# A change to a kernel

A Trainium2 kernel in Tile for eight cores. Each change is traced through the code before it is run; then its result is given, and at the end why.

## The inputs

From the reference program:

~~~python
D_MODEL = 1024
BATCH = 1
SEQ = 1024
DEPTH = 2
GRID_W = 64
CTX_LEN = 256
HEAD_DIM = 64
SWA_HEADS = 6
SWA_KV_HEADS = 2
WINDOW = 128
GLB_HEADS = 6
GLB_KV_HEADS = 2
MLA_HEADS = 4
MLA_NOPE_DIM = 64
MLA_ROPE_DIM = 32
MLA_V_DIM = 64
MLA_Q_RANK = 256
MLA_KV_RANK = 128
MIX_WIDTH = (SWA_HEADS + GLB_HEADS) * HEAD_DIM + MLA_HEADS * MLA_V_DIM
BLOCK = 128
ROPE_THETA = 10000.0
N_EXPERTS = 16
N_GROUPS = 4
EXPERTS_PER_GROUP = N_EXPERTS // N_GROUPS
TOPK_GROUPS = 1
GROUP_SCORE_TOPK = 2
TOP_K = 2
D_EXPERT = 512
D_SHARED = 512
MOE_BLOCK = 128
EPS = 1e-6
NEG_INF = -1e30
IN_SPLIT_SIZES = (SWA_HEADS * HEAD_DIM, SWA_KV_HEADS * HEAD_DIM, SWA_KV_HEADS * HEAD_DIM,
                  GLB_HEADS * HEAD_DIM, GLB_KV_HEADS * HEAD_DIM, GLB_KV_HEADS * HEAD_DIM,
                  MLA_Q_RANK, MLA_KV_RANK, MLA_ROPE_DIM)
IN_WIDTH = sum(IN_SPLIT_SIZES)
IN_SPLIT_POINTS = tuple(int(p) for p in np.cumsum(IN_SPLIT_SIZES)[:-1])
_drawn_inputs = setup_float32
def setup_float32(seed: int = 0) -> dict:
    key = jax.random.key(0)
    ks = jax.random.split(key, 26)
    L, D, E = DEPTH, D_MODEL, N_EXPERTS
    def nrm(k, shape, s):
        return jax.random.normal(k, shape, jnp.float32) * s
    return {
        "x": nrm(ks[0], (BATCH, SEQ, D), 1.0),
        "c": nrm(ks[1], (BATCH, D), 1.0),
        "ctx": nrm(ks[2], (BATCH, CTX_LEN, D), 1.0),
        "c_ctx": nrm(ks[3], (D,), 1.0),
        "w_mod": nrm(ks[4], (L, D, 6 * D), 0.5 * D ** -0.5),
        "b_mod": nrm(ks[5], (L, 6 * D), 0.02),
        "norm_mix_g": 1.0 + nrm(ks[6], (L, D), 0.1),
        "norm_ffn_g": 1.0 + nrm(ks[7], (L, D), 0.1),
        "w_in": nrm(ks[8], (L, D, IN_WIDTH), D ** -0.5),
        "w_out": nrm(ks[9], (L, MIX_WIDTH, D), MIX_WIDTH ** -0.5),
        "swa_sink": nrm(ks[10], (L, SWA_HEADS), 0.5),
        "glb_q_gain": 1.0 + nrm(ks[11], (L, HEAD_DIM), 0.1),
        "glb_k_gain": 1.0 + nrm(ks[12], (L, HEAD_DIM), 0.1),
        "mla_q_gain": 1.0 + nrm(ks[13], (L, MLA_Q_RANK), 0.1),
        "mla_w_uq": nrm(ks[14], (L, MLA_Q_RANK, MLA_HEADS * (MLA_NOPE_DIM + MLA_ROPE_DIM)), MLA_Q_RANK ** -0.5),
        "mla_kv_gain": 1.0 + nrm(ks[15], (L, MLA_KV_RANK), 0.1),
        "mla_w_ukv": nrm(ks[16], (L, MLA_KV_RANK, MLA_HEADS * (MLA_NOPE_DIM + MLA_V_DIM)), MLA_KV_RANK ** -0.5),
        "router_w": nrm(ks[17], (D, E), D ** -0.5),
        "router_bias": nrm(ks[18], (E,), 0.01),
        "exp_w_gate": nrm(ks[19], (L, E, D, D_EXPERT), D ** -0.5),
        "exp_w_up": nrm(ks[20], (L, E, D, D_EXPERT), D ** -0.5),
        "exp_w_down": nrm(ks[21], (L, E, D_EXPERT, D), D_EXPERT ** -0.5),
        "shr_w_gate": nrm(ks[22], (L, D, D_SHARED), D ** -0.5),
        "shr_w_up": nrm(ks[23], (L, D, D_SHARED), D ** -0.5),
        "shr_w_down": nrm(ks[24], (L, D_SHARED, D), D_SHARED ** -0.5),
        "final_norm_g": 1.0 + nrm(ks[25], (D,), 0.1),
    }
def setup_float32(seed=0):
    import zlib
    import numpy as np
    out = dict(_drawn_inputs(seed))
    spreads = {}
    factors = {'swa_sink': 8.0, 'glb_q_gain': 5.028, 'glb_k_gain': 6.778, 'mla_q_gain': 4.125}
    for name, (base, spread) in spreads.items():
        noise = np.random.default_rng([zlib.crc32(name.encode()), seed]).standard_normal(out[name].shape)
        drawn = base * np.exp(spread * noise) if base else spread * noise
        out[name] = __import__('jax').numpy.asarray(drawn.astype(out[name].dtype))
    for name, factor in factors.items():
        out[name] = (out[name] * factor).astype(out[name].dtype)
    return out
def setup_inputs():
    return {k: jnp.asarray(v).astype(jnp.bfloat16) for k, v in setup_float32(0).items()}
~~~

## The kernel

This version passes the check below. Parts that the changes do not touch are left out, as marked.

~~~python
import numpy as np
import concourse.bass as bass
import concourse.tile as tile
from concourse import mybir
F32 = mybir.dt.float32
F16 = mybir.dt.float16
BF16 = mybir.dt.bfloat16
I32 = mybir.dt.int32
U32 = mybir.dt.uint32
AF = mybir.ActivationFunctionType
ALU = mybir.AluOpType
AX = mybir.AxisListType
G8 = [list(range(8))]
CAP = 64
# ... lines 15 to 24 left out
def _constants():
# ... lines 26 to 37 left out
    for r in range(8):
# ... lines 39 to 64 left out
        mask[r, :, 256:384] = prev.T
        mask[r, :, 384:512] = nxt.T
# ... lines 67 to 69 left out
def kernel(tc, ins, outs):
    nc = tc.nc
    V, S, P, T = nc.vector, nc.scalar, nc.gpsimd, nc.tensor
# ... lines 73 to 77 left out
    def mm(o, l, r, start, stop, tp=None):
        T.matmul(o, lhsT=l, rhs=r, start=start, stop=stop, skip_group_check=True,
                 **({"tile_position": tp} if tp is not None else {}))
    def bc(ap, axis, n):
        a = ap.unsqueeze(axis)
        shp = list(a.shape)
        shp[axis] = n
        return a.to_broadcast(shp)
# ... lines 86 to 100 left out
    with es:
# ... lines 102 to 104 left out
        big = es.enter_context(tc.sbuf_pool(name="big", bufs=1))
# ... lines 106 to 121 left out
        wm0 = big.tile([128, 8, 1024], BF16, name="wm0", tag="bigA")
# ... lines 123 to 139 left out
        id16, ltri, ones16, iota1 = k16[:, 0:128], k16[:, 128:256], k16[:, 256:384], k16[:, 384:448]
        grp16, exp16 = k16[:, 448:464], k16[:, 464:480]
        idb = cp.tile([128, 128], BF16, name="idb")
        V.tensor_copy(idb[:], id16)
# ... lines 144 to 220 left out
        def mod_vec(pm, l):
            msend = cp.tile([128, 6, 2], F32, name=f"msend{l}")
            bv = colv[:, vofs["b"] + 6 * l:vofs["b"] + 6 * l + 6]
            d = V.tensor_tensor(msend[:], pm[:], bc(bv, 2, 2), ALU.add)
# ... lines 225 to 228 left out
        def mod_coef(l):
# ... lines 230 to 235 left out
            V.scalar_tensor_tensor(a1[:], mv[:, 8:16, :], 1.0, bc(nmg, 2, 2), ALU.add, ALU.mult)
            V.scalar_tensor_tensor(a2[:], mv[:, 32:40, :], 1.0, bc(nfg, 2, 2), ALU.add, ALU.mult)
            V.tensor_scalar(m5[:], mv[:, 40:48, :], 0.5, None, ALU.mult)
            return a1, mv[:, 0:8, :], mv[:, 16:24, :], a2, mv[:, 24:32, :], m5
        with tc.psum_pool(name="ps0", bufs=2) as ps:
            pv = ps.tile([128, 64], BF16, name="pv")
            T.transpose(pv[:], vecA[:], idb[0:64, 0:64])
# ... lines 243 to 247 left out
            for hh in range(2):
                px = ps.tile([128, 4, 128], BF16, name="px")
                for c in range(4):
                    T.transpose(px[:, c, :], xin[:, (hh * 4 + c) * 128:(hh * 4 + c + 1) * 128], idb[:])
                V.tensor_copy(xT[:, hh * 4:hh * 4 + 4, 0:128], px[:])
            pc = ps.tile([128, 8, 32], BF16, name="pc")
            for c in range(8):
                T.transpose(pc[:, c, :], cin[:, c * 128:(c + 1) * 128], idb[0:32, 0:32])
# ... lines 256 to 263 left out
            gated(T.transpose(pv[:], vecB[:], idb[0:64, 0:64]))
# ... lines 265 to 288 left out
        def newton_rsqrt(ms, w, tag=""):
            yi = npl.tile([128, w], I32, name="nwi" + tag)
            tt = npl.tile([128, w], F32, name="nwt" + tag)
            V.tensor_scalar(yi[:], ms.bitcast(I32), -0.5, float(0x5F3759DF), ALU.mult, ALU.add)
# ... lines 293 to 316 left out
        def norm_mod(ps, a, b, n, ex, tag="pn"):
            if ex is None:
                rs = sumsq(ps, n, tag)
                t = npl.tile([128, 8, 160], F32, name="nt")
                for hh in range(2):
                    V.tensor_tensor(t[:, hh * 4:hh * 4 + 4, 0:n], xT[:, hh * 4:hh * 4 + 4, 0:n], bc(rs[:, 0:n], 1, 4), ALU.mult)
# ... lines 323 to 335 left out
            for q in range(4):
                o = slice(2 * q, 2 * q + 2)
                V.tensor_tensor(t[:, o, 0:n], t[:, o, 0:n], bc(rs[:, 0:n], 1, 2), ALU.mult)
# ... lines 339 to 356 left out
        for pr in range(2):
            for hf in range(2):
                P.tensor_copy(gw[:, :, hf, pr, :], gv[:, :, hf, 1 - pr, :])
# ... lines 360 to 374 left out
        for l in range(2):
# ... lines 376 to 380 left out
            vxt = big.tile([128, 18, 4, 65], F16, name="VX", tag="bigA")
# ... lines 382 to 399 left out
            with cc as cc, tc.psum_pool(name=f"psq{l}", bufs=1) as ps:
# ... lines 401 to 439 left out
                V.tensor_reduce(sums[:, 0:8], h8(sqt[:]), AX.X, ALU.add)
                V.tensor_scalar(st[:, 0:8], sums[:, 0:8], 1.0 / 64, EPS, ALU.mult, ALU.add)
                swap_copy(xgs[:], qa[1][:], 16)
                for o, i, tab in ((ta, qa[1][:], CT), (tb, xgs[:], ST)):
                    V.tensor_tensor(o[:, 0:6, :], h8(i)[:, 0:6, :], bc(tab[:, 0, :], 1, 6), ALU.mult)
                    V.tensor_tensor(o[:, 6:8, :], h8(i)[:, 6:8, :], bc(tab[:, 1, :], 1, 2), ALU.mult)
# ... lines 446 to 450 left out
                V.tensor_tensor(tc_[:], h8(xs[:]), bc(rope16[:, 0:64], 1, 8), ALU.mult)
                V.tensor_tensor(td[:], h8(xss[:]), bc(rope16[:, 64:128], 1, 8), ALU.mult)
# ... lines 453 to 462 left out
                V.tensor_tensor(gr[:], ta[:], bc(rst[:, 0:8], 2, 64), ALU.mult)
                gate[0] = S.activation(cq[:], qc[:], AF.Square)
                lat = tmp.tile([128, 384], F16, name="lat")
                gated(S.activation(lat[:, 256:384], qa[3][:, 0:128], AF.Copy, scale=rst[:, 9:10]))
                gated(S.activation(lat[:, 0:256], qa[2][:, 256:512], AF.Copy, scale=rst[:, 8:9]))
# ... lines 468 to 480 left out
                V.tensor_reduce(sums[:, 10:18], h8(cq[:]), AX.X, ALU.add)
                c2 = tmp.tile([128, 1], F32, name="c2")
                V.tensor_reduce(c2[64:96, :], sums[64:96, 14:18], AX.X, ALU.add)
                V.tensor_reduce(c2[96:128, :], sums[96:128, 10:12], AX.X, ALU.add)
# ... lines 485 to 489 left out
                V.tensor_tensor(h8(cn[:]), h8(qc[:]), bc(rsc[:, 0:8], 2, 64), ALU.mult)
# ... lines 491 to 496 left out
                for h in (6, 7, 0, 1, 2, 3, 4, 5):
                    T.transpose(pt2[:, h, :], sr[:, h, :], id16)
                V.tensor_scalar(KO[0:64, 0:2, 0:128], pt2[:, 6:8, :], 0.125, None, ALU.mult)
                pt = ps.tile([64, 8, 128], F16, name="pt", tag="pt", bufs=2)
                for h in (6, 7, 0, 1, 2, 3, 4, 5):
                    T.transpose(pt[:, h, :], gr[:, h, :], id16)
# ... lines 503 to 509 left out
                for c in (6, 7, 0, 1, 2, 3, 4, 5):
                    T.transpose(pt3[:, c, :] if c < 6 else ptk[:, c - 6, :], cn[:, 64 * c:64 * c + 64], id16)
# ... lines 512 to 519 left out
                T.transpose(pl[:, 2, :], lat[:, 256:384], id16)
                T.transpose(pl[64:96, 3, :], krr[:], id16, tile_position=(0, 64))
                for k in range(2):
                    T.transpose(pl[:, k, :], lat[:, 128 * k:128 * k + 128], id16)
# ... lines 524 to 526 left out
                V.tensor_copy(KMO[64:96, :, 0:128], bc(pl[64:96, 3, :], 1, 4))
                V.tensor_copy(KMO[64:96, :, 128:160], bc(p4[0:32, 2, 3, :], 1, 4))
# ... lines 529 to 545 left out
                hold = big.tile([128, 8192], F16, name="hold", tag="bigB")
# ... lines 547 to 559 left out
                pw = ps.tile([128, 256], F32, name="pw", tag="pt", bufs=2)
                mm(pw[:].rearrange("p (h d) -> p h d", h=4), KLT[:, 0:128], ukv4[:, :, 64:128], True, True)
                S.copy(vx[:, 4:8, :], pw[:].rearrange("p (h d) -> p h d", h=4))
# ... lines 563 to 568 left out
            nctx = 0 if last else 1
# ... lines 570 to 587 left out
            def stage1(ps, G):
# ... lines 589 to 597 left out
                for h in range(nh):
                    q = QM[:, h, 0:128] if mla else Q[:, qv, h * 128:(h + 1) * 128]
                    kch = kc[0:kd, h if mla else g, :]
                    for part in range(nparts):
# ... lines 602 to 619 left out
                        V.tensor_reduce(pmax[:, h, part:part + 1], s[:, 0:w], AX.X, ALU.max)
                        yield
                with nc.allow_low_precision(reason="row max rounded to f16"):
                    V.tensor_reduce(nmx[:, hb:hb + nh], pmax[:, 0:nh, 0:nparts], AX.X, ALU.max, negate=True)
# ... lines 624 to 628 left out
                if nctx:
# ... lines 630 to 633 left out
                    with nc.allow_low_precision(reason="row max rounded to f16"):
                        V.tensor_reduce(nmc[0:ncp, g:g + 1], s[0:ncp, 0:256], AX.X, ALU.max, negate=True)
# ... lines 636 to 641 left out
                if mla:
                    for h in range(4):
                        mm(pr[96:97, 128 * h:128 * h + 128], nmx[:, hb + h:hb + h + 1], id16, h == 0, True, (0, 96))
                    S.copy(QM[96:97, :, 0:128], pr[96:97, :].rearrange("p (h t) -> p h t", h=4))
                    if nctx:
                        pr2 = ps.tile([128, 512], F32, name="pr2", tag="sm", bufs=3)
                        mm(pr2[96:97, 0:128], nmc[:, g:g + 1], id16, True, True, (0, 96))
                        S.copy(QM[96:97, :, 128:160], pr2[96:97, 0:128].rearrange("p (h t) -> p h t", h=4))
                else:
                    for h in range(3):
                        mm(pr[64:65, 128 * h:128 * h + 128], nmx[:, hb + h:hb + h + 1], id16, h == 0, True, (0, 64))
                    nq = 384
                    if nctx:
                        mm(pr[64:65, 384:480], nmc[0:96, g:g + 1], id16[0:96, 0:96], False, True, (0, 64))
# ... lines 656 to 658 left out
            def stage2(ps, G):
# ... lines 660 to 673 left out
                if mla and nctx:
                    pairs += [[("m", 0)], [("m", 1)]]
                pend = []
                def flush():
                    pe, pair = pend.pop(0)
                    for i, (kind, bi) in enumerate(pair):
                        if kind == "m":
                            for h in range(4):
                                pv(pe[:, i, :], 32 * h, 32, vals("c", bi, h), 260, 32 * h)
                            continue
                        for h in range(nh):
                            rhs = vals(kind, bi, h)
                            pv(pe[:, i, :], 128 * h, 128, rhs, 65 * h)
                            if nctx and kind == "c" and not mla:
                                pv(pe[:, i, :], 384 + 32 * h, 32, rhs, 260, 32 * h)
                for pair in pairs:
                    stt = ps.tile([128, 1, 512], F32, name="stt", tag="stt", bufs=3)
                    w = 512 if mla else (480 if pair[0][0] == "c" and nctx else 384)
                    for i, (kind, bi) in enumerate(pair):
# ... lines 693 to 700 left out
                        else:
# ... lines 702 to 708 left out
                            if swa and kind == "x" and bi != 1:
                                mo = 256 if bi == 0 else 384
                                mm(stt[:, i, 0:384].rearrange("p (h t) -> p h t", h=3), idb[:],
                                   bc(maskt[:, mo:mo + 128], 1, 3), False, True)
# ... lines 713 to 730 left out
                V.tensor_tensor(OX[:, hb:hb + nh, :], ov[:, :, 0:64], bc(den[:, 0:nh], 2, 64), ALU.mult)
                if nctx:
# ... lines 733 to 740 left out
            def mla_queries(ps):
# ... lines 742 to 747 left out
                if nctx:
# ... lines 749 to 755 left out
                P.tensor_tensor(q1[:], qm[:, :, 64:96], bc(rC8, 1, 4), ALU.mult)
# ... lines 757 to 759 left out
                for a_ in range(2):
                    for b_ in range(2):
                        P.tensor_tensor(q25[:, :, a_, b_, :], qv5[:, :, a_, 1 - b_, :], bc(s85[:, a_, b_, :], 1, 4), ALU.mult)
# ... lines 763 to 766 left out
                for h in range(4):
                    T.transpose(ptq[0:96, h, :], qm[:, h, :], id16)
                    if nctx:
                        T.transpose(ptq[0:96, 4 + h, 0:32], qmc[:, h, :], id16[0:32, 0:32])
                S.copy(QM[0:96, :, 0:128], ptq[0:96, 0:4, :])
                if nctx:
                    S.copy(QM[0:96, :, 128:160], ptq[0:96, 4:8, 0:32])
                yield
            with tc.psum_pool(name=f"psa{l}", bufs=1) as ps, tc.manual_schedule(engines={mybir.EngineType.PE}):
# ... lines 776 to 778 left out
                n = 160 if nctx else 128
# ... lines 780 to 782 left out
                def turn_out(ks, groups, tag):
                    pt_ = ps.tile([128, 1024], F16, name="po", tag=tag, bufs=3)
                    for i, k in enumerate(ks):
                        T.transpose(pt_[:, 128 * i:128 * i + 128], oxf[:, 128 * k:128 * k + 128], id16)
                    for g in groups if nctx else ():
                        ncp = 128 if g == 4 else 96
                        T.transpose(pt_[0:64, 512 + 96 * g:512 + 96 * g + ncp], OC[0:ncp, g, :], id16[0:ncp, 0:ncp])
# ... lines 790 to 796 left out
                    if nctx:
# ... lines 798 to 837 left out
                mq = mla_queries(ps)
                i1, i2, ahead = 0, 0, 0
                while i2 < 5:
                    if i1 == 5 and i2 >= gate3 and s3 is not None:
                        r3 = next(s3, "end")
                        if r3 == "end":
                            s3 = None
                        else:
                            gate3 = max(gate3, r3)
                    if mq is not None and (i1 or ahead > 3):
                        if next(mq, "end") == "end":
                            mq = None
                    if i1 < 5:
                        assert i1 < 3 or mq is None
                        if next(s1[i1], "end") == "end":
                            i1 += 1
                            ahead = 0
                        else:
                            ahead += 1
                    for _ in range(2):
                        if i2 < 5 and (i2 < i1 - 1 or (i2 == i1 - 1 and (ahead >= 2 or i1 == 5))):
                            if next(s2[i2], "end") == "end":
                                i2 += 1
                if s3 is not None:
                    next(s3, None)
                    next(s3, None)
                turn_out((1, 2), (1,), "stt")
                while s3 is not None and next(s3, "end") != "end":
                    pass
                for c in range(8):
                    outp(c, (1, 2))
                for c in range(8):
                    py = acc[c // 3][:, c % 3, :]
                    if c in (3, 4, 5):
                        xm = tmp.tile([128, 160], F32, name="xm", tag=f"xm{c}")
                    for v in range(nctx + 1):
                        o_ = slice(0, 128) if v == 0 else slice(128, 160)
                        if c in (3, 4, 5):
                            S.activation(xm[:, o_], py[:, o_], AF.Copy, scale=m2[:, c, v:v + 1])
                            P.tensor_tensor(xT[:, c, o_], xT[:, c, o_], xm[:, o_], ALU.add)
                        else:
                            V.scalar_tensor_tensor(xT[:, c, o_], py[:, o_], m2[:, c, v:v + 1], xT[:, c, o_], ALU.mult, ALU.add)
            dump(f"xa{l}", xT[:])
            tms.close()
            sg, su, sd = shw
            eg, eu = egu
            tms = ExitStack()
            tmp = tms.enter_context(tc.sbuf_pool(name=f"tM{l}", bufs=1))
            if l == 0:
                wm1 = tmp.tile([128, 7168], F16, name="wm1", tag="ay")[:, 0:6144].bitcast(BF16).rearrange("p (k n) -> p k n", k=8)
                load(wm1, ins["w_mod"][1], 2)
            ed = load_ed(l)
            h2 = tmp.tile([128, 1024], F16, name="h2")
            h2c = tmp.tile([128, 1024], F16, name="h2c")
            SEL = tmp.tile([128, 2, 16, 64], F16, name="SEL")
            WT = tmp.tile([128, 8, 160], F16, name="WT")
            sact = tmp.tile([128, 4, 160], F16, name="sact")
            nv = 2 if nctx else 1
            M = tmp.tile([128, 2, 16], F16, name="M")
            GT = tmp.tile([128, 2, 16], F16, name="GT")
            rv = tmp.tile([128, 2, 16], F16, name="rv")
            cnt = tmp.tile([1, 16], F32, name="cnt")
            call = tmp.tile([1, 8, 16], F32, name="call")
            cmx = tmp.tile([1, 1], I32, name="cmx")
            wmx = tmp.tile([1, 16], F32, name="wmx")
# ... lines 903 to 908 stand in the diff
            def select(r):
                for v in range(nv):
                    pp = 128 if v == 0 else 32
                    E_ = V
                    if r:
                        V.tensor_scalar(rv[0:pp, v, :], rv[0:pp, v, :], -float(CAP), None, ALU.add)
                    for h in range(2):
                        E_.tensor_tensor(SEL[0:pp, v, h::2, :], bc(iota1[0:pp, :], 1, 8), bc(rv[0:pp, v, 8 * h:8 * h + 8], 2, 64), ALU.is_equal)
            def silu_mul(pg, pu, o, w, j):
                th_ = gl[j % 2]
                S.activation(th_[:, 0:w], pg[:, 0:w], AF.Tanh, scale=0.5)
                V.scalar_tensor_tensor(th_[:, 0:w], th_[:, 0:w], 1.0, pg[:, 0:w], ALU.add, ALU.mult)
                V.tensor_tensor(o, th_[:, 0:w], pu[:, 0:w], ALU.mult)
            def v8(ap):
                return ap.rearrange("p (r s) -> p r s", r=8)
            def glu_shared(ps, j):
                pg = ps.tile([128, 2, 256], F32, name="pg", tag=f"gx{j % 3}")
                for i, w_ in enumerate((sg, su)):
# ... lines 927 to 932 stand in the diff
                norm_mod(ps, a2, b2, n, ex2, "gx3")
                if nctx:
                    P.memset(h2c[:], 0.0)
                    P.memset(SEL[:, 1], 0.0)
                pl = ps.tile([128, 2, 16], F32, name="plg", tag="pnf")
                if nctx:
                    plc = ps.tile([32, 16], F32, name="plc", tag="gx3")
                for k in range(8):
# ... lines 941 to 946 stand in the diff
                S.activation(ex[:, 0, :], pl[:, 0, :], AF.Exp, scale=-1.0)
                if nctx:
                    S.activation(ex[0:32, 1, :], plc[:], AF.Exp, scale=-1.0)
                scr = tmp.tile([128, 2, 16], F32, name="scr")
                bi = tmp.tile([128, 2, 16], F32, name="bi")
                V.tensor_scalar(scr[:, 0:nv], ex[:, 0:nv], 1.0, None, ALU.add)
                V.reciprocal(scr[:, 0:nv], scr[:, 0:nv])
                V.tensor_tensor(bi[:, 0:nv], scr[:, 0:nv], bc(rbias[:], 1, nv), ALU.add)
                b4 = bi[:, 0:nv].rearrange("p v (g a b) -> p (v g) a b", g=4, a=2)
                sums2 = tmp.tile([128, 8, 6], F32, name="sums2")
                for o_, (x0, x1) in enumerate((((0, 0), (0, 1)), ((1, 0), (1, 1)), ((0, 0), (1, 0)), ((0, 1), (1, 1)), ((0, 0), (1, 1)), ((0, 1), (1, 0)))):
                    V.tensor_tensor(sums2[:, 0:4 * nv, o_], b4[:, :, x0[0], x0[1]], b4[:, :, x1[0], x1[1]], ALU.add)
                m1 = tmp.tile([128, 2, 8], F32, name="m1")
                V.memset(m1[:], -3e38)
                V.tensor_reduce(m1[:, 0:nv, 0:4], sums2[:, 0:4 * nv].rearrange("p (v g) o -> p v g o", g=4), AX.X, ALU.max)
                mx8 = tmp.tile([128, 2, 8], F32, name="mx8")
                gi8 = tmp.tile([128, 2, 8], U32, name="gi8")
                my8 = tmp.tile([128, 2, 8], F32, name="my8")
                ei8 = tmp.tile([128, 2, 8], U32, name="ei8")
                for v in range(nv):
                    V.max(mx8[:, v], m1[:, v])
                for v in range(nv):
                    V.max_index(gi8[:, v], mx8[:, v], m1[:, v])
                ne = tmp.tile([128, 2, 16], F32, name="ne")
                V.tensor_tensor(ne[:, 0:nv], bc(grp16, 1, nv), gi8[:, 0:nv, 0:1].to_broadcast([128, nv, 16]), ALU.not_equal)
                V.scalar_tensor_tensor(bi[:, 0:nv], ne[:, 0:nv], -2e30, bi[:, 0:nv], ALU.mult, ALU.add)
                for v in range(nv):
                    V.max(my8[:, v], bi[:, v])
                for v in range(nv):
                    V.max_index(ei8[:, v], my8[:, v], bi[:, v])
                kk = tmp.tile([128, 2, 2, 16], F16, name="kk")
                V.tensor_tensor(kk[:, 0:nv], bc(bc(exp16, 1, 2), 1, nv), bc(ei8[:, 0:nv, 0:2], 3, 16), ALU.is_equal)
                V.tensor_tensor(M[:, 0:nv], kk[:, 0:nv, 0], kk[:, 0:nv, 1], ALU.add)
                if l == 0:
                    pm = ps.tile([128, 6, 2], F32, name="pm", tag="y", bufs=3)
                for hh in range(2):
                    p2 = ps.tile([128, 4, 128], F16, name="p2", tag="y", bufs=3)
                    for c in range(4):
                        T.transpose(p2[:, c, :], hT[:, 4 * hh + c, 0:128], id16)
                    S.copy(h2[:, 512 * hh:512 * hh + 512], p2[:].rearrange("p c t -> p (c t)"))
                    if l == 0:
                        mod_mm(pm, wm1, range(3 * hh, 3 * hh + 3))
                if nctx:
                    p3 = ps.tile([32, 8, 128], F16, name="p3", tag="y", bufs=3)
                    for c in range(8):
                        T.transpose(p3[:, c, :], hT[:, c, 128:160], id16)
                    S.copy(h2c[0:32, :], p3[:].rearrange("p c t -> p (c t)"))
                if l == 0:
                    mod_vec(pm, 1)
                glu_shared(ps, 0)
                if not nctx:
                    glu_shared(ps, 1)
                pk = ps.tile([128, 2, 16], F32, name="pk", tag="pnf")
                mm(pk[:, 0, :], ltri, M[:, 0, :], True, True)
                if nctx:
                    pkc = ps.tile([32, 16], F32, name="pkc", tag="gx3")
                    mm(pkc[:], ones16[:, 0:32], M[:, 0, :], True, False)
                    mm(pkc[:], ltri[0:32, 0:32], M[0:32, 1, :], False, True)
                V.memset(rv[:], 0.0)
                V.scalar_tensor_tensor(rv[:, 0, :], pk[:, 0, :], 1.0, M[:, 0, :], ALU.add, ALU.mult)
                if nctx:
                    V.scalar_tensor_tensor(rv[0:32, 1, :], pkc[:], 1.0, M[0:32, 1, :], ALU.add, ALU.mult)
                pcn = ps.tile([1, 16], F32, name="pcn", tag="y", bufs=3)
                mm(pcn[:], ones16[:, 0:1], M[:, 0, :], True, not nctx)
# ... lines 1011 to 1019 stand in the diff
                V.reciprocal(sm_[:, 0:nv], sm_[:, 0:nv])
                V.tensor_tensor(GT[:, 0:nv], scr[:, 0:nv], bc(sm_[:, 0:nv], 2, 16), ALU.mult)
            dump(f"M{l}", M[:])
            dump(f"h2{l}", hT[:])
            dump(f"GT{l}", GT[:])
            gather(call[:], cnt[:], ("repeat", "R p n -> S p R n"))
            px_done = []
# ... lines 1027 to 1039 stand in the diff
                                if nctx:
                                    mm(px[:], h2c[:, 128 * c:128 * c + 128],
                                       SEL[:, 1, 8 * hf:8 * hf + 8, :].rearrange("p e s -> p (e s)"), False, True)
                                ev = evac(Xs[:, c, 512 * hf:512 * hf + 512], px[:])
                        px_done.append(ev)
                        incs.append(cc.remote_dma_broadcast_einops(
                            Xr[:, c0:c1], Xs[:, c0:c1, :].rearrange("p c (s x) -> p c s x", s=8),
                            remote_sem=cc.sems[q], rearrange="R p c S x -> S p c R x"))
                    for q, (c0, c1) in enumerate(parts):
                        cc.wait_inc(cc.sems[q], incs[q], acquire=[Xr[:, c0:c1]])
                return Xr
            parts = ((0, 4), (4, 6), (6, 8))
            def glu_mm(gx, e, j, Xr, regs, c0, c1):
                for t_, w_ in ((gx[2 * (j % 2)], eg[e]), (gx[2 * (j % 2) + 1], eu[e])):
                    for k in range(c0, c1):
                        o_, r_ = v8(t_[:]), Xr[:, k, :, 64 * e:64 * e + 64]
                        if regs is not None:
                            o_, r_ = o_.shape_from_register(regs[1]), r_.shape_from_register(regs[0])
                        mm(o_, w_[:, k, 128 * j:128 * j + 128], r_, k == 0, k == 7)
            def glu_act(gx, e, j, regs):
                pg, pu, o = gx[2 * (j % 2)], gx[2 * (j % 2) + 1], act[e][:, j, :]
                if regs is None:
                    silu_mul(pg, pu, o, 512, j)
                    return
                th_, gc, uc = gl[j % 2][:], gl[2][:], gl[3][:]
                def on(r, ap):
                    return v8(ap).shape_from_register(r)
                S.activation(on(regs[4], th_), on(regs[4], pg[:]), AF.Tanh, scale=0.5)
                S.activation(on(regs[4], gc), on(regs[4], pg[:]), AF.Copy)
                S.activation(on(regs[4], uc), on(regs[4], pu[:]), AF.Copy)
                V.scalar_tensor_tensor(th_, th_, 1.0, gc, ALU.add, ALU.mult)
                V.tensor_tensor(o, th_, uc, ALU.mult)
            def add_x(c, py):
                V.scalar_tensor_tensor(xT[:, c, 0:128], py[:, 0:128], m5[:, c, 0:1], xT[:, c, 0:128], ALU.mult, ALU.add)
                if nctx:
                    V.scalar_tensor_tensor(xT[:, c, 128:160], py[:, 128:160], m5[:, c, 1:2], xT[:, c, 128:160], ALU.mult, ALU.add)
            def shared(ps):
                for c in range(8):
                    py = ps.tile([128, 512], F32, name="py", tag="y", bufs=3)
                    for k in range(4):
                        mm(py[:, 0:n], sd[:, k, 128 * c:128 * c + 128], sact[:, k, 0:n], k == 0, k == 3)
                    if c % 2 == 0:
                        add_x(c, py)
                        continue
                    xm = tmp.tile([128, 160], F32, name="xm", tag="xm")
                    for v in range(nctx + 1):
                        o_ = slice(0, 128) if v == 0 else slice(128, 160)
                        S.activation(xm[:, o_], py[:, o_], AF.Copy, scale=m5[:, c, v:v + 1])
                    P.tensor_tensor(xT[:, c, 0:n], xT[:, c, 0:n], xm[:, 0:n], ALU.add)
            def widths():
                regs = []
                for e in range(2):
                    val = nc.values_load(wid[0:1, e:e + 1], engines=[mybir.EngineType.PE, mybir.EngineType.DVE, mybir.EngineType.Activation], min_val=1, max_val=CAP)
                    rs_ = [T.shape_register(2 * e), T.shape_register(2 * e + 1), V.shape_register(2 * e), V.shape_register(2 * e + 1), S.shape_register(e)]
                    T.move_shape(rs_[0:2], [[(128, 8), (1, val)], [(64, 8), (1, val)]])
                    V.move_shape(rs_[2:4], [[(64, 8), (1, val)], [(128, 8), (1, val)]])
                    S.move_shape(rs_[4:5], [[(64, 8), (1, val)]])
                    regs.append(rs_)
                return regs
            def weigh():
                for v in range(nv):
                    pp = 128 if v == 0 else 32
                    for h in range(2):
                        P.tensor_tensor(SEL[0:pp, v, h::2, :], SEL[0:pp, v, h::2, :], bc(GT[0:pp, v, 8 * h:8 * h + 8], 2, 64), ALU.mult)
            def weights(ps):
                for q in range(2):
                    pw = ps.tile([128, 4, 160], F16, name="pw", tag="y", bufs=3)
                    for i in range(4):
                        r = 4 * q + i
                        T.transpose(pw[:, i, 0:128], SEL[:, 0, 2 * r:2 * r + 2, :].rearrange("p e s -> p (e s)"), id16)
                        if nctx:
                            T.transpose(pw[:, i, 128:160], SEL[0:32, 1, 2 * r:2 * r + 2, :].rearrange("p e s -> p (e s)"), id16[0:32, 0:32])
                    V.tensor_copy(WT[:, 4 * q:4 * q + 4, 0:n], pw[:, :, 0:n])
            def glu(ps, Xr, gx, regs):
                for j in range(2):
                    glu_mm(gx, 0, j, Xr, regs[0], *parts[0])
                for c0, c1 in parts[1:]:
                    for j in range(2):
                        glu_mm(gx, 0, j, Xr, regs[0], c0, c1)
                for j in range(2):
                    glu_act(gx, 0, j, regs[0])
                weights(ps)
                for e, j in ((0, 2), (0, 3), (1, 0), (1, 1), (1, 2), (1, 3)):
                    glu_mm(gx, e, j, Xr, regs[e], 0, 8)
                    glu_act(gx, e, j, regs[e])
            def experts(ps, Xr, regs, fin=False):
                ys = big.tile([128, 8, 1024], F16, name="ys", tag="bigA")
                yr = big.tile([128, 8, 1024], F16, name="yr", tag="bigB")
                outs_ = [yr[:]]
                if fin:
                    fa = wp.tile([128, 8, 1696], BF16, name="fa", tag="wi")[:].rearrange("p k n -> p (k n)")[:, 0:12288]
                    fa = fa.bitcast(F32).rearrange("p (r c) -> p r c", r=8)
                    fq = wp.tile([128, 8, 512], BF16, name="fq", tag="eg0")[:].rearrange("p k n -> p (k n)")
                    fq = fq.bitcast(F32).rearrange("p (r c) -> p r c", r=8)
                    stg = wp.tile([128, 8, 512], BF16, name="stg", tag="eu0")[:].rearrange("p k n -> p (k n)").bitcast(F32)
                    id32 = stg[:, 1024:1152]
                    P.tensor_copy(id32, idb[:])
                    rsa = tmp.tile([128, 8, 1], F32, name="rsa")
                    outs_ += [fa, fq, rsa[:]]
                with tc.collective(replica_groups=G8, shared_outs=outs_, sems=8 if fin else 3) as cc, \
                        tc.manual_schedule(engines={mybir.EngineType.PE}):
                    incs = []
                    def down(c):
                        t_ = yT[c % 3]
                        for e in range(2):
                            py = ps.tile([128, 512], F32, name="pyy", tag="y", bufs=3)
                            for k in range(4):
                                o_, r_ = v8(py[:]), v8(act[e][:, k, :])
                                if regs[e] is not None:
                                    o_, r_ = o_.shape_from_register(regs[e][1]), r_.shape_from_register(regs[e][1])
                                mm(o_, ed[e][:, k, 128 * c:128 * c + 128], r_, k == 0, k == 3)
                            if regs[e] is None:
                                V.tensor_copy(t_[:, :, e, :], v8(py[:]))
                            else:
                                V.tensor_copy(t_[:, :, e, :].shape_from_register(regs[e][3]), v8(py[:]).shape_from_register(regs[e][2]))
                    def turn(c):
                        pt_ = ps.tile([128, 8, 128], F16, name="ptt", tag=f"gx{c % 4}")
                        for o in range(8):
                            T.transpose(pt_[:, o, :], yT[c % 3][:, o].rearrange("p e s -> p (e s)"), id16)
                        for hf in range(2):
                            o = slice(4 * hf, 4 * hf + 4)
                            (V.tensor_copy if c in (1, 3, 5) else S.copy)(ys[:, o, 128 * c:128 * c + 128], pt_[:, o, :])
                        if c in (2, 5, 7):
                            d = slice(384 * len(incs), 128 * c + 128)
                            incs.append(cc.remote_dma_broadcast_einops(yr[:, :, d], ys[:, :, d], remote_sem=cc.sems[len(incs)],
# ... lines 1165 to 1174 left out
                        for r in range(8):
                            mm(py[:, 0:n], yr[:, r, 128 * c:128 * c + 128], WT[:, r, 0:n], r == 0, r == 7)
                        add_x(c, py)
                    if fin:
                        sq = npl.tile([128, 8, 160], BF16, name="sq")
                        pn = ps.tile([128, 1], F32, name="pnf", tag="pnf")
                        fn = colv[:, vofs["fn"]:vofs["fn"] + 8]
                        def squares(q):
                            S.activation(sq[:, 2 * q:2 * q + 2, 0:128], xT[:, 2 * q:2 * q + 2, 0:128], AF.Square)
                            for c in (2 * q, 2 * q + 1):
                                mm(pn[:], sq[:, c, 0:128], onesb[:, 0:1], c == 0, c == 7)
                        def finish(q):
                            xs = stg[:, 1152 + 256 * (q % 2):1408 + 256 * (q % 2)].rearrange("p (k t) -> p k t", k=2)
                            pz = ps.tile([128, 2, 128], F32, name="pz", tag=f"gx{q}")
                            for k in range(2):
                                c = 2 * q + k
                                S.activation(xs[:, k, :], xT[:, c, 0:128], AF.Copy, scale=fn[:, c:c + 1])
                                T.transpose(pz[:, k, :], xs[:, k, :], id32)
                            o = slice(256 * q, 256 * q + 256)
                            V.tensor_copy(stg[:, o], pz[:].rearrange("p k t -> p (k t)"))
                            incs.append(cc.remote_dma_broadcast_einops(fa[:, :, o] if q < 3 else fq, stg[:, o], remote_sem=cc.sems[3 + q],
                                                                       repeat="R p c -> S p R c"))
                        for c in range(8):
                            combine(c)
                            if c in (2, 4, 6):
                                squares(c // 2 - 1)
                                finish(c // 2 - 1)
                        squares(3)
                        ms = npl.tile([128, 1], F32, name="msf")
                        V.tensor_scalar(ms[:], pn[:], 1.0 / 1024, EPS, ALU.mult, ALU.add)
                        rs = newton_rsqrt(ms[:], 1, "f")
                        inc_r = cc.remote_dma_broadcast_einops(rsa[:], rs, remote_sem=cc.sems[7], repeat="R p c -> S p R c")
                        finish(3)
                        for q in range(3):
                            cc.wait_inc(cc.sems[3 + q], incs[3 + q], acquire=[fa[:, :, 256 * q:256 * q + 256]])
                        cc.wait_inc(cc.sems[6], incs[6], acquire=[fq])
                        cc.wait_inc(cc.sems[7], inc_r, acquire=[rsa[:]])
                    else:
                        for c in range(8):
                            combine(c)
                if fin:
                    oa = big.tile([128, 8, 1024], BF16, name="oa", tag="bigA")
                    for q in range(4):
                        o = slice(256 * q, 256 * q + 256)
                        for r in range(8):
                            src = fa[:, r, o] if q < 3 else fq[:, r, :]
                            if r % 3 == 1:
                                S.activation(oa[:, r, o], src, AF.Copy, scale=rsa[:, r, 0:1])
                            else:
# ... lines 1224 to 1236 stand in the diff
                    ay = tmp.tile([128, 7168], F16, name="ay", tag="ay")
# ... lines 1238 to 1243 stand in the diff
                if l == 0:
                    win = load_wi(1)
                experts(ps, Xr, regs, last)
                if l == 0:
                    coef.append(mod_coef(1))
                    ex1 = expand(coef[1][0], coef[1][1], 160)
                    rt = build_tables(1)
                V.tensor_reduce(cmx[:], call[:].rearrange("p r n -> p (r n)"), AX.X, ALU.max)
            dump(f"xm{l}", xT[:])
            mval = nc.values_load(cmx[0:1, 0:1], min_val=0, max_val=160)
            with tc.If(mval > CAP):
                if last:
                    egn, eun = load_gu(l, 1)
                    eg, eu = [egn[0], eg[1]], [eun[0], eu[1]]
                with tc.psum_pool(name=f"psf{l}", bufs=1) as ps:
                    for r in range(1, 3):
                        Xr = dispatch(ps, r)
                        gx = [ps.tile([128, 512], F32, name=f"gx{i}", tag=f"gx{i}") for i in range(4)]
                        weigh()
                        glu(ps, Xr, gx, [None, None])
                        experts(ps, Xr, [None, None], last and r == 2)
            tms.close()
~~~

## The check

Each version is built for the chip and then run in the instruction-level simulator with its race detector on. The run must end, and the outputs must be finite and agree with the reference within bounds. A version can fail by a data race, a semaphore race, a deadlock, NaN or inf, wrong values, a read of memory that it has not written, or a refusal by the build. The simulator fills memory that was never written with NaN and refuses most reads of bytes that still belong to an earlier tile. Tile gives a tile its slot at its first write; tiles of one tag take their slots in the order in which the code first writes them, while other ready work may be reordered; a deadlock over slots is found when the kernel is built.

## Change 1, to the kernel above

~~~diff
--- before.py
+++ after.py
@@ -903,6 +903,8 @@
             wsel = tmp.tile([1, 2, 16], F32, name="wsel")
             wsum = tmp.tile([1, 2], F32, name="wsum")
             wid = tmp.tile([1, 2], I32, name="wid")
+            lmx = tmp.tile([1, 1], F32, name="lmx")
+            lwi = tmp.tile([1, 1], I32, name="lwi")
             gl = [tmp.tile([128, 512], F16, name=f"gl{i}") for i in range(4)]
             for t_ in gl:
                 P.memset(t_[:].bitcast(F32), 0.0)
@@ -927,6 +929,7 @@
                     for k in range(8):
                         mm(pg[:, i, 0:n], w_[:, k, 128 * j:128 * j + 128], hT[:, k, 0:n], k == 0 and i == 0, k == 7)
                 silu_mul(pg[:, 0], pg[:, 1], sact[:, j, 0:n], n, j)
+            Xs0 = [None]
             pst = ExitStack()
             ps = pst.enter_context(tc.psum_pool(name=f"psm{l}", bufs=1))
             with tc.manual_schedule(engines={mybir.EngineType.PE}):
@@ -941,6 +944,9 @@
                     mm(pl[:, 0, :], hT[:, k, 0:128], rw[:, k, :], k == 0, k == 7)
                     if nctx:
                         mm(plc[:], hT[:, k, 128:160], rw[:, k, :], k == 0, k == 7)
+                Xs0[0] = big.tile([128, 8, 1024], BF16, name="Xs", tag="bigA")
+                for q in range(4):
+                    P.memset(Xs0[0][:, 2 * q:2 * q + 2, :].bitcast(F32), 0.0)
                 ex = tmp.tile([128, 2, 16], F32, name="ex")
                 if nctx:
                     V.memset(ex[:], 0.0)
@@ -1011,9 +1017,17 @@
                 if nctx:
                     mm(pcn[:], ones16[0:32, 0:1], M[0:32, 1, :], False, True)
                 V.tensor_copy(cnt[:], pcn[:])
+                V.tensor_reduce(lmx[:], pcn[:], AX.X, ALU.max)
+                V.tensor_scalar(lwi[:], lmx[:], 1.0, float(CAP), ALU.max, ALU.min)
                 select(0)
-                for j in range(1 if nctx else 2, 4):
-                    glu_shared(ps, j)
+                if nctx:
+                    glu_shared(ps, 1)
+                lval = nc.values_load(lwi[0:1, 0:1], engines=[mybir.EngineType.PE, mybir.EngineType.DVE, mybir.EngineType.Activation],
+                                      min_val=1, max_val=CAP)
+                lregs = [T.shape_register(4), V.shape_register(4), S.shape_register(2)]
+                for E_, r_ in zip((T, V, S), lregs):
+                    E_.move_shape([r_], [[(64, 8), (1, lval)]])
+                glu_shared(ps, 2)
                 V.tensor_tensor(scr[:, 0:nv], scr[:, 0:nv], M[:, 0:nv], ALU.mult)
                 sm_ = tmp.tile([128, 2], F32, name="sm_")
                 V.tensor_reduce(sm_[:, 0:nv], scr[:, 0:nv], AX.X, ALU.add)
@@ -1027,13 +1041,27 @@
             def dispatch(ps, r):
                 if r:
                     select(r)
-                Xs = big.tile([128, 8, 1024], BF16, name="Xs", tag="bigA")
+                Xs = Xs0[0] if r == 0 else big.tile([128, 8, 1024], BF16, name="Xs", tag="bigA")
                 Xr = big.tile([128, 8, 8, 128], BF16, name="Xr", tag="bigB")
                 with tc.collective(replica_groups=G8, shared_outs=[Xr[:]], sems=3) as cc:
                     incs = []
                     for q, (c0, c1) in enumerate(parts):
                         for c in range(c0, c1):
                             for hf in range(2):
+                                if not r:
+                                    px = ps.tile([128, 512], F32, name="px", tag="y", bufs=3)
+                                    po = v8(px[:]).shape_from_register(lregs[0])
+                                    mm(po, h2[:, 128 * c:128 * c + 128], SEL[:, 0, 8 * hf:8 * hf + 8, :].shape_from_register(lregs[0]),
+                                       True, not nctx)
+                                    if nctx:
+                                        mm(po, h2c[:, 128 * c:128 * c + 128], SEL[:, 1, 8 * hf:8 * hf + 8, :].shape_from_register(lregs[0]),
+                                           False, True)
+                                    xo, xi = v8(Xs[:, c, 512 * hf:512 * hf + 512]), v8(px[:])
+                                    if hf:
+                                        ev = S.activation(xo.shape_from_register(lregs[2]), xi.shape_from_register(lregs[2]), AF.Copy)
+                                    else:
+                                        ev = V.tensor_copy(xo.shape_from_register(lregs[1]), xi.shape_from_register(lregs[1]))
+                                    continue
                                 px = ps.tile([128, 512], F32, name="px", tag="y", bufs=3)
                                 mm(px[:], h2[:, 128 * c:128 * c + 128], SEL[:, 0, 8 * hf:8 * hf + 8, :].rearrange("p e s -> p (e s)"),
                                    True, not nctx)
@@ -1224,13 +1252,13 @@
                                 V.tensor_scalar(oa[:, r, o], src, rsa[:, r, 0:1], None, ALU.mult)
                         nc.sync.dma_start(out=out[0, :, o].rearrange("(r p) c -> p r c", p=128), in_=oa[:, :, o])
             with pst:
-                gx = [ps.tile([128, 512], F32, name=f"gx{i}", tag=f"gx{i}") for i in range(4)]
                 with tc.manual_schedule(engines={mybir.EngineType.PE}):
                     Xr = dispatch(ps, 0)
                     V.tensor_reduce(wmx[:], call[:].rearrange("p r n -> p n r"), AX.X, ALU.max)
                     V.tensor_tensor(wsel[:], bc(wmx[:], 1, 2), maskt[0:1, 512:544].rearrange("p (e n) -> p e n", e=2), ALU.mult)
                     V.tensor_reduce(wsum[:], wsel[:], AX.X, ALU.max)
                     V.tensor_scalar(wid[:], wsum[:], 1.0, float(CAP), ALU.max, ALU.min)
+                    glu_shared(ps, 3)
                     regs = widths()
                     shared(ps)
                     weigh()
@@ -1238,6 +1266,7 @@
                     act = [ay[:, 2048 * e:2048 * e + 2048].bitcast(BF16).rearrange("p (k n) -> p k n", k=4) for e in range(2)]
                     yT = [ay[:, 4096 + 1024 * i:5120 + 1024 * i].rearrange("p (o e s) -> p o e s", o=8, e=2) for i in range(3)]
                     P.memset(ay[:, 4096:7168].bitcast(F32), 0.0)
+                    gx = [ps.tile([128, 512], F32, name=f"gx{i}", tag=f"gx{i}") for i in range(4)]
                     glu(ps, Xr, gx, regs)
                     if l == 0:
                         mod_gather(1)
~~~

### Trace

1. The diff, hunk by hunk.
 - Adds `lmx` ([1,1] F32) and `lwi` ([1,1] I32) to `tmp`.
 - Adds the holder `Xs0 = [None]`.
 - After the router matmuls, creates `Xs` in `big`, tag `bigA`, and zeroes it with four Pool memsets.
 - After `pcn`, reduces it to `lwi`, loads `lval` on PE, DVE and Activation, and fills T register 4, V register 4 and S register 2. `glu_shared` now runs for 1 (if `nctx`) and 2 here; 3 leaves.
 - `dispatch(ps, 0)` uses the early `Xs` and narrows matmuls and evacuations to `lval` columns per expert.
 - `gx` tile() calls move to just before `glu`; `glu_shared(ps, 3)` comes after the `wid` computation.

2. `lmx`, `lwi`: the writers are `V.tensor_reduce(lmx[:], pcn[:], AX.X, ALU.max)` and `V.tensor_scalar(lwi[:], lmx[:], 1.0, float(CAP), ALU.max, ALU.min)`. VectorE may read fp32 PSUM, and `pcn` is [1,16], completely written by the matmul with start True and, under `nctx`, the second one that stops the group. The result is [1,1]. The int32 output from small whole floats matches the form of `wid`. Growth in SBUF is a few tens of bytes per partition, so no sum is needed.

3. `Xs` under `bigA`, bufs=1. Who holds the slot at the memset? `vxt` (tag `bigA`) holds it until attention's last value read; those reads precede the router in code. Order of first writes of the tag in a layer: `VX`, `Xs`, `ys` (then `oa` on the final layer). Before the change it was the same sequence, with `Xs` written later. No other printed tile takes `bigA` between the router and dispatch; `wm1` is in `tmp` under `ay`. The Pool memset simply waits for `VX` to be released. Do the Pool instructions behind it include something that attention needs? Attention's Pool work, such as `mla_queries` and the `xT` additions, stands earlier in the code and does not depend on the memset, so no cycle appears.

4. Memset extent: for q=0, `Xs0[0][:, 0:2, :]` is [128,2,1024] bf16, [128,2,512] as fp32; q=3 covers 6:8. Together they cover all 8 × 1024 columns. The GpSimd write is to SBUF, which it may touch. Later partial writes by V and S go to a tile that Tile tracks, so write-after-write ordering across engines comes from its semaphores.

5. Are the columns left out of the matmul really zero? `rv` is (rank+1)·M, and `select(0)` sets SEL where `iota1` equals `rv`. The line that builds `iota1` is left out; the unmodified dispatch depends on the 64 slots counting ranks. An expert with count k fills slots 0 to k−1 only, and `lmx` is the largest local count over all 16 experts, context rows included since `pcn` adds `M[0:32, 1, :]`. `ltri` continues the context ranks after all x tokens, via `ones16[:, 0:32]` in `pkc`, so ranks stay below that count. Example: counts up to 23 give `lval`=23, and slots 23..63 of every expert hold zero products, matching the memset. A count above 64 clamps to 64, the full slot range; a count of 0 gives 1, and slot 0 is then a written zero.

6. Receivers: `glu_mm` reads `Xr[:, k, :, 64e:64e+64]` narrowed by `wid`, a maximum over cores. A sender with `lval` below that width supplies memset zeros there. The DMA sends whole `Xs` chunks, every byte of which has been written. This closes the read of unwritten memory.

7. Shapes: the register holds [(64,8),(1,lval)]. `SEL[:, 0, 8hf:8hf+8, :]` has expert step 64, inner step 1. `v8(px[:])` has steps 64 and 1 over 512 fp32. `v8(Xs[:, c, 512hf:512hf+512])` has the same. All three agree, and offsets come from the base AP: c=0 hf=0 starts at 0; c=7 hf=1 starts at 512 of row 7. One T register serves both output and moving operand, as `down` does with `regs[e][1]`; the S and V copies use one 64-step register for both sides, which fits here as both steps are 64.

8. PSUM in dispatch: `px` is one 2 KiB bank under `y`, three slots. The first matmul starts the group, clearing bits in the bank; the second accumulates in exactly the same 8 × lval columns. Under not `nctx`, the first also stops. Evacuation reads exactly those columns, so stale columns beyond `lval` are never read. The Trainium skill says a `first_mm` clears bits over the bank and not data, which does no harm here. The next `px` is another slot, and reuse waits for the reader; engines therefore do not meet in one bank.

9. Control flow: `continue` belongs to the `hf` loop. `px_done.append(ev)` sits in the `q` loop; after hf=1 `ev` is the S activation, defined in every trip. The sends and `incs` stay once per part: parts (0,4), (4,6), (6,8) give three sends on `cc.sems[0..2]` with three waits, so the semaphore arithmetic is unchanged.

10. Registers: `widths` uses T 0..3, V 0..3 and S 0..1. New T 4, V 4 and S 2 do not collide, so the later `move_shape` calls cannot disturb dispatch. Each engine in `engines=[...]` is the one that moves its own register. How many registers exist is not printed. Layer 1's refill depends on its own `lwi`, which follows layer 0's result through `xT`.

11. PE order with the load: `pcn` matmuls, `glu_shared(1)` (if `nctx`), load, `glu_shared(2)`. The load waits for `lwi`, which needs only `pcn`, already issued on PE. V and S produce or await the same value without needing later PE work. No wait cycle.

12. `glu_shared(3)` moved: tag `gx{3%3}` = `gx0`. Order of first writes in `gx0`: j=0, j=3, then `gx[0]` in `glu`. The code writes them in that order, and the tile() calls are now in it too, `gx` being created after. `gx3` serves `norm_mod`, `plc` and `pkc` before `gx[3]`. Does `shared` read `sact[:, 3]` before its write? The call `shared(ps)` follows it in code, with `widths()` between, so the write comes first. Slices 0,1,2,3 are each written once in both the `nctx` and the other case. It uses `gl[1]`, `n` columns, before `glu_act` reuses that buffer; the stale columns hold memset zeros or finite values.

13. `hT`, `sg` and `su` are now read after `Xr` exists. Their allocation lines are left out; the printed users of `bigB` are `hold`, `Xr` and `yr`, and no printed line puts `hT` there. Nothing printed rewrites `hT` before the read.

14. Overflow rounds: `r` of 1 or 2 takes a fresh `Xs` and the old full path, after `ys` has left the slot.

15. Weighing: the riskiest new access is a receiver's read of `Xr` columns beyond the sender's `lval`. It is closed by `P.memset(Xs0[0][:, 2 * q:2 * q + 2, :].bitcast(F32), 0.0)` over all four q. What remains is the unseen register limit and the unseen home of `hT`. The printed lines support a pass.

Verdict before the run: it passes the check (chance of passing: 82 in 100).

### Result

The version was refused by the build.

~~~text
AssertionError: this matmul with shape_from_register operands is refused. Verified on hardware, with 128 partitions in rhs and in out at tile_position (0, 0): bf16 without a perf_mode; fp8 DoubleRow / DoubleRowSwInterleave without is_transpose. Got perf_mode=None, rhs dtype float16, 128 partitions in rhs and 128 in out at (0, 0), is_transpose=false on TRN2
~~~

## Trying a fix

The message refuses a matmul whose operands take their shape from a register: its rhs is float16, with `perf_mode=None`. Without a perf mode bf16 is the dtype named; the 128 partitions in rhs and in out at (0, 0) agree with the verified form. Change 1's matmuls in `dispatch(ps, 0)` do this: `SEL[:, 0, ...]` and, under `nctx`, `SEL[:, 1, ...]` go through `lregs[0]`, and `SEL` is allocated `F16`. Step 7 checked steps and offsets, not dtypes. The register matmuls in `glu_mm` read the bf16 `Xr`, and those in `down` the bf16 view `act`. A repair can supply bf16 to both new matmuls while gate weights stay float16. `SEL` holds only 0 and 1 until `weigh()`, and `Xs` is bf16 anyway, so `SEL`, `h2` and `h2c` can be bf16. `weigh()` then writes float16 over the same bytes, and the transposes read that view. This keeps the narrowing and takes no space.

~~~diff
--- before.py
+++ after.py
@@ -888,7 +888,7 @@
                 load(wm1, ins["w_mod"][1], 2)
             ed = load_ed(l)
-            h2 = tmp.tile([128, 1024], F16, name="h2")
-            h2c = tmp.tile([128, 1024], F16, name="h2c")
-            SEL = tmp.tile([128, 2, 16, 64], F16, name="SEL")
+            h2 = tmp.tile([128, 1024], BF16, name="h2")
+            h2c = tmp.tile([128, 1024], BF16, name="h2c")
+            SEL = tmp.tile([128, 2, 16, 64], BF16, name="SEL")
             WT = tmp.tile([128, 8, 160], F16, name="WT")
             sact = tmp.tile([128, 4, 160], F16, name="sact")
@@ -1129,5 +1129,5 @@
                     pp = 128 if v == 0 else 32
                     for h in range(2):
-                        P.tensor_tensor(SEL[0:pp, v, h::2, :], SEL[0:pp, v, h::2, :], bc(GT[0:pp, v, 8 * h:8 * h + 8], 2, 64), ALU.mult)
+                        P.tensor_tensor(SEL[0:pp, v, h::2, :].bitcast(F16), SEL[0:pp, v, h::2, :], bc(GT[0:pp, v, 8 * h:8 * h + 8], 2, 64), ALU.mult)
             def weights(ps):
                 for q in range(2):
@@ -1135,7 +1135,7 @@
                     for i in range(4):
                         r = 4 * q + i
-                        T.transpose(pw[:, i, 0:128], SEL[:, 0, 2 * r:2 * r + 2, :].rearrange("p e s -> p (e s)"), id16)
+                        T.transpose(pw[:, i, 0:128], SEL[:, 0, 2 * r:2 * r + 2, :].rearrange("p e s -> p (e s)").bitcast(F16), id16)
                         if nctx:
-                            T.transpose(pw[:, i, 128:160], SEL[0:32, 1, 2 * r:2 * r + 2, :].rearrange("p e s -> p (e s)"), id16[0:32, 0:32])
+                            T.transpose(pw[:, i, 128:160], SEL[0:32, 1, 2 * r:2 * r + 2, :].rearrange("p e s -> p (e s)").bitcast(F16), id16[0:32, 0:32])
                     V.tensor_copy(WT[:, 4 * q:4 * q + 4, 0:n], pw[:, :, 0:n])
             def glu(ps, Xr, gx, regs):
~~~

Both operands of each narrowed matmul are bf16 now. Each output column has at most one nonzero product, by exactly 1, so rounding `h2` early gives the values that `Xs` already took. The weights stay float16, and the element-wise overwrite keeps each address and width. No tile grows. The remaining risks are the bitcast of a stepped slice, the unprinted count of shape registers and a fault after the refusal that has not yet shown. A pass is likelier than not. Chance of passing: 76 in 100.

The patched version passed the check.

The run, which was not on a chip, confirms that the build accepts both narrowed matmuls with bf16 operands and that the outputs stay within bounds with float16 gate weights in the same bytes. The patch cures the fault. It gives up no part of the change and adds no wait. The edits were run only together, so none is proven alone, and the message names only the dtype of the rhs. The argument that each column has at most one nonzero product, and that early rounding changes nothing, rests in part on the lines that build `iota1`, `ltri` and `hT`, which are left out. Nor does the pass show that the overflow rounds ran.

## Why change 1 failed

The rule that decides the case comes from the message: the build accepts a matmul with register-held shapes only in forms verified on hardware, and without a perf mode the verified dtype is bf16, with 128 partitions in rhs and in out at tile position (0, 0).

Before the change, dispatch fed the same F16 tiles to plain matmuls whose shapes were fixed, so this rule did not apply to them. The build had accepted that version.

On a chip. The build refuses this version, so no program exists and nothing reaches a chip.

The trace in hindsight. Step 7 went wrong by leaving out the dtype; what it says of steps and offsets holds. It closed on "One T register serves both output and moving operand, as `down` does with `regs[e][1]`". That assumed that a register-shaped matmul is legal for any operand the plain one takes. The comparison itself held the clue: the moving operands of the register-shaped matmuls already there were declared or viewed as BF16, while `SEL` was declared F16. The printed code could raise the doubt, since no printed register-shaped matmul of the passing version streamed float16; the exact list of accepted forms stood only in the message.

Step 15 then weighed the register limit and the home of `hT` as the open points, neither of which is what the message reports. The patched version passed with both left as the change had them. The sentence "The printed lines support a pass" fell with step 7. Steps 5 and 6, on the zero columns and the memset that supplies them to receivers, are deciding steps that hold.

To carry over. When a change gives an existing plain matmul register-held shapes, compare the moving operand's dtype, the perf_mode, the partition counts, the tile_position and is_transpose with the register-shaped matmuls the build already accepts, since here float16 was refused where bf16 was allowed.
